# A change to a kernel

A Trainium2 kernel in raw Bass. Each change is traced through the code before it is run; then its result is given, and at the end why.

## The inputs

From the reference program:

~~~python
D_MODEL = 2048
BATCH = 1
SEQ = 512
DEPTH = 1
MEM_LEN = 256
A_HEADS = 6
A_HEAD_DIM = 128
A_KV_RANK = 256
IDX_HEADS = 16
IDX_DIM = 64
TOPK_MAX = 256
Q_BLOCK = 128
B_HEADS = 12
B_KV_HEADS = 2
B_HEAD_DIM = 64
WINDOW = 128
BAND_BLOCK = 128
C_HEADS = 4
C_HEAD_DIM = 128
NUM_BUCKETS = 32
MAX_DISTANCE = 128
EPS = 1e-6
A_WIDTH = A_HEADS * A_HEAD_DIM
B_WIDTH = B_HEADS * B_HEAD_DIM
B_KV_WIDTH = B_KV_HEADS * B_HEAD_DIM
C_WIDTH = C_HEADS * C_HEAD_DIM
N_BRANCH = 3
IN_SIZES = (A_WIDTH, A_KV_RANK, IDX_HEADS * IDX_DIM, IDX_DIM, IDX_HEADS, A_WIDTH,
            B_WIDTH, B_KV_WIDTH, B_KV_WIDTH, B_WIDTH,
            C_WIDTH, C_WIDTH,
            N_BRANCH * D_MODEL)
IN_COLS = sum(IN_SIZES)
HEAD_DIM = 64
MIX_WIDTH = D_MODEL
N_HEADS_A = (MIX_WIDTH // 2) // HEAD_DIM
N_HEADS_B = (MIX_WIDTH // 2) // HEAD_DIM
WIDTH_A = N_HEADS_A * HEAD_DIM
WIDTH_B = N_HEADS_B * HEAD_DIM
IN_WIDTH = 4 * WIDTH_A + 4 * WIDTH_B
T5_MAX_DISTANCE = 1024
GRID_W = 64
NA_ROWS = 8
def setup_inputs(seed=0):
    out = dict(first_inputs(seed))
    for name, value in second_inputs(seed + 1).items():
        if name != "x":
            out[name + "_2"] = value
    return out
def setup_inputs(seed=0):
    import zlib
    import numpy as np
    out = dict(_drawn_inputs(seed))
    spreads = {}
    factors = {'norm_g': 4.299,
     'kv_norm_g': 8.0,
     'idx_k_ln_g': 7.492,
     'idx_k_ln_b': 8.0,
     'q_norm_a': 8.0,
     'k_norm_a': 8.0,
     'q_norm_b': 8.0,
     'k_norm_b': 8.0,
     'sinks_b': 27.52,
     'mem_norm_g': 8.0,
     'q_norm_c': 8.0,
     'k_norm_c': 8.0,
     'gate_bias': 8.0,
     't5_bias_2': 7.757,
     'na_rpb_2': 6.154,
     'ln_bias_2': 2.842}
    for name, (base, spread) in spreads.items():
        noise = np.random.default_rng([zlib.crc32(name.encode()), seed]).standard_normal(out[name].shape)
        drawn = base * np.exp(spread * noise) if base else spread * noise
        out[name] = __import__('jax').numpy.asarray(drawn.astype(out[name].dtype))
    for name, factor in factors.items():
        out[name] = (out[name] * factor).astype(out[name].dtype)
    return out
~~~

## The kernel

This version passes the check below. Parts that the changes do not touch are left out, as marked.

~~~python
from contextlib import ExitStack
import numpy as np
import concourse.bass as bass
from concourse import mybir
F32 = mybir.dt.float32
F32R = mybir.dt.float32r
ACT = mybir.ActivationFunctionType
ALU = mybir.AluOpType
AX = mybir.AxisListType
P = 128
D, T, MEM = 2048, 512, 256
KT = D // P
# ... lines 13 to 28 left out
G_UP, G_WO, G_IN2, G_OUT2 = 52, 60, 68, 100
# ... lines 30 to 94 left out
def build_kernel(nc, wst, xt_in, mem_in, par_in, con_in, pos_in, tab1_in, tab2_in, rpb_in, lng_in, lnb_in, out):
# ... lines 96 to 113 left out
    with ctx:
# ... lines 115 to 322 left out
        def split_hi(act, c, s, early=False):
            act.wait_ge(w_loaded[s], 8 * (c - s) - 16)
            act.wait_ge(chunk_used, c - 3 if early else c - 1)
            act.activation(w_hi[s][:], w_raw[s][:], ACT.Copy).then_inc(hi_ready, 1)
        def split_lo(dve, c, s):
            dve.wait_ge(hi_ready, c + 1)
            dve.tensor_tensor(w_lo[s][:], w_raw[s][:], w_hi[s][:].bitcast(F32), ALU.subtract).then_inc(lo_ready, 1)
# ... lines 330 to 380 left out
        PARTS_1 = ((0, 3), (3, 6), (6, 10), (10, 14), (14, 15), (15, 16))
        PARTS_2 = ((0, 4), (4, 8), (14, 15), (8, 10), (10, 14), (15, 16))
# ... lines 383 to 416 left out
        def _(sp):
# ... lines 418 to 458 left out
            with sp.Fori(G_IQ, G_OUT2 + 1) as g:
# ... lines 460 to 465 left out
            def load_y(n):
                k0, k1 = PARTS_2[Y_LOADS[n]]
                sp.dma_start(o_raw[:, k0:k1, :], y_d[k0:k1].rearrange("n p t -> p n t")).then_inc(y_loaded[n], 16)
            sp.wait_ge(chunk_used, 2 * G_OUT2 - 1)
# ... lines 470 to 473 left out
            last_weights(2 * G_OUT2 + 2)
            sp.wait_ge(chunk_used, 2 * G_OUT2)
# ... lines 476 to 479 left out
            for c in range(2 * G_OUT2 + 3, 2 * N_GROUPS):
# ... lines 481 to 494 left out
        def _(pe):
# ... lines 496 to 797 left out
            def up_group(j, first=False):
                for s in range(2):
                    chunk_ready(pe, 2 * j + (2 * G_UP + s))
                    for kt in range(CK):
                        k = CK * s + kt
                        if first:
                            parts_split(pe, k, PARTS_1, 0)
# ... lines 805 to 930 left out
            def y_split(pe, k):
                for n, (k0, k1) in enumerate(PARTS_2):
                    if k == k0:
                        pe.wait_ge(oh_s, len(PARTS_1) + n + 1)
                        pe.wait_ge(olo_s, len(PARTS_1) + n + 1)
# ... lines 936 to 947 left out
            def early_products(c, kts):
                if 0 in kts:
                    chunk_ready(pe, 2 * G_OUT2 + c)
# ... lines 951 to 967 left out
            def out_group(n_out, s):
# ... lines 969 to 979 left out
                for c in range(4):
# ... lines 981 to 990 left out
                    if not early:
                        chunk_ready(pe, 2 * G_OUT2 + 4 * n_out + c)
# ... lines 993 to 997 left out
            for b in range(TB):
# ... lines 999 to 1004 left out
                for c in range(4):
                    if b == 0:
                        chunk_ready(pe, 2 * G_OUT2 + 12 + c)
# ... lines 1008 to 1015 left out
        def _(act):
# ... lines 1017 to 1079 left out
            split_hi(act, 8, 0, early=True)
            act.wait_ge(rs_s, 3)
            act.activation(ssk[:, 8:16], ssk[:, 0:8], ACT.Sqrt).then_inc(rt_s, 1)
            split_hi(act, 9, 1, early=True)
# ... lines 1084 to 1087 left out
            for c in (9, 10, 11):
                if c > 9:
                    split_hi(act, c, c % 2)
                for i in range(4 * (c - 8), 4 * (c - 8) + 4):
                    tr_hi(i)
            split_hi(act, 12, 0)
            act.wait_ge(w_loaded[1], 16 * 5)
            copy(ik_hi_w[:], w_raw[1][:]).then_inc(hi_ready, 1)
            def hi2(g):
                split_hi(act, 2 * g + 1, 1)
                split_hi(act, 2 * g + 2, 0)
# ... lines 1099 to 1111 left out
            split_hi(act, 14, 0)
# ... lines 1113 to 1128 left out
            split_hi(act, 2 * G_IQ, 0)
            kv_out(1)
            split_hi(act, 2 * G_IQ + 1, 1)
# ... lines 1132 to 1137 left out
            split_hi(act, 2 * G_IQ + 2, 0)
            root(4, 24)
            split_hi(act, 2 * G_IQ + 3, 1)
            iq_out(G_IQ, 0)
            split_hi(act, 2 * G_IQ + 4, 0)
            root(5, 8)
            split_hi(act, 2 * G_IQ + 5, 1)
            iq_out(G_IQ + 1, 1)
            split_hi(act, 2 * G_IQ + 6, 0)
            split_hi(act, 2 * G_IQ + 7, 1)
            iq_out(G_IQ + 2, 0)
            split_hi(act, 2 * G_IQ + 8, 0)
# ... lines 1150 to 1182 left out
            def idx_act(i, last=False):
                for par in range(2):
                    g, t = 2 * i + (G_MIX + par), 2 * i + par
                    for e in range(2):
# ... lines 1187 to 1192 left out
                        split_hi(act, 2 * g + (1 + e), 1 - e)
# ... lines 1194 to 1234 left out
            def mix_item(kind, it0, i, par, last=False):
                it = 2 * i + (it0 + par)
                g = 2 * i + (G_MIX + 6 + it0 + par)
                for hs in range(4):
                    if hs == 0:
                        split_hi(act, 2 * g + 1, 1)
                    att_act(kind, it, hs, params[:, bass.ds(4 * i + (PAR["sink"][0] + 2 * par), 2)] if kind == "B" else None, last)
                    if hs == 2:
                        split_hi(act, 2 * g + 2, 0)
                if last:
                    act.wait_ge(o_ready, 18)
                    for p in range(2):
                        part_hi(PARTS_1, p, 1)
                mix_out(g, i, par, 6 + it0)
            for kind, it0, n in (("B", 2, ITEMS_B), ("C", 8, ITEMS_C), ("A", 12, ITEMS_A)):
                with act.Fori(0, n // 2 - (kind == "A")) as i:
                    for par in range(2):
                        mix_item(kind, it0, i, par)
            for par in range(2):
                mix_item("A", 12, ITEMS_A // 2 - 1, par, last=(par == 1))
            for p in range(2, 4):
                part_hi(PARTS_1, p, 1)
            split_hi(act, 2 * G_UP + 1, 1)
            for p in range(4, 6):
                part_hi(PARTS_1, p, 1)
            def up_hi_out(j):
                act.wait_ge(up_ch, 5 * j + 5)
                copy(act_a[0][:, bass.ds(2 * j, 2), :], m_acc[:], scale=0.5).then_inc(up_hi, 1)
            split_hi(act, 2 * G_UP + 2, 0)
            up_hi_out(0)
            with act.Fori(1, 8) as j:
                hi2(j + G_UP)
                up_hi_out(j)
            with act.Fori(0, 4) as i:
                for s in range(2):
                    g = 2 * i + (G_WO + s)
                    hi2(g)
                    act.wait_ge(x1f_s, 4 * i + (2 * s + 6))
                    copy(act_b[0][:, bass.ds(4 * i + 2 * s, 2), :], stage[s][:]).then_inc(x1h_s, 1)
            def exp2(kind, step, cc):
                u, w = unit_of(step, cc), 512 if kind == "A2" else 256
                slot, off = at2(kind, cc)
                for e in range(2):
                    pr = prob[:, 2 * slot + e, off:off + w]
                    act.wait_ge(m2_ready, 2 * u + (e + 1))
                    act.activation(pr, pr, ACT.Exp, bias=nmx[:, cc, e:e + 1], accum_out=rs[:, cc, e:e + 1]).then_inc(e2_ready, 1)
            def last_hi(k, par):
                act.wait_ge(o2_ready, k + 1)
                copy(act_b[0][:, k, :], o_st[par][:]).then_inc(oh_s, 1)
            def y_hi(p):
                k0, k1 = PARTS_2[p]
                act.wait_ge(y_loaded[Y_LOADS.index(p)], 32)
                copy(act_b[0][:, k0:k1, :], o_raw[:, k0:k1, :]).then_inc(oh_s, 1)
            def pair_step(step, par, kind, before, new, final=False):
                for cc in range(4):
                    g = 2 * step + (G_IN2 + cc // 2)
                    if kind:
                        split_hi(act, 2 * g + (cc % 2 + 1), 1 - cc % 2)
                        if cc % 2 == 0:
                            for c in (cc, cc + 1):
                                exp2(kind, step, c)
                    if new:
                        if not kind:
                            split_hi(act, 2 * g + (cc % 2 + 1), 1 - cc % 2)
                        if cc == 1:
                            summed(g)
                            dst, src = q_rows(new, qkvg[1 - par][0][:], bank[0][:])
                            copy(dst, src)
                            dst, src = q_rows(new, q_raw[new == "N2"][:], bank[0][:])
                            copy(dst, src).then_inc(ev_act, 1)
                        elif cc == 3:
                            if final:
                                for p in range(2):
                                    y_hi(p)
                            summed(g)
                            if not (isinstance(step, int) and step == 0):
                                act.wait_ge(ev_dve, evac_dve(step - 1, 1))
                            act.activation(th_2[:, par, :], bank[in2_banks(kind, cc)[1]][:], ACT.Tanh, scale=0.5).then_inc(ev_act, 1)
            pair_step(0, 1, None, None, "A2")
            pair_step(1, 0, "A2", None, "A2")
            with act.Fori(0, 3) as i:
                pair_step(2 * i + 2, 1, "A2", "A2", "A2")
                pair_step(2 * i + 3, 0, "A2", "A2", "A2")
            pair_step(8, 1, "A2", "A2", "N2")
            pair_step(9, 0, "M2", "A2", "N2")
            with act.Fori(0, 2) as i:
                pair_step(2 * i + 10, 1, "M2", "M2", "N2")
                pair_step(2 * i + 11, 0, "M2", "M2", "N2")
            pair_step(14, 1, "M2", "M2", "N2")
            pair_step(15, 0, "M2", "M2", "N2", final=True)
            split_hi(act, 2 * G_OUT2 + 1, 1)
            for c in range(4):
                exp2("M2", 16, c)
            last_hi(14, 0)
# ... lines 1329 to 1334 stand in the diff
                act.wait_ge(w_loaded[c % 2], 8 * (2 * G_OUT2 + c - c % 2) - 16)
                act.wait_ge(chunk_used, 2 * G_OUT2 + (12 if c == 15 else 11))
                act.activation(last_hi_w[c - 12][:], w_raw[c % 2][:], ACT.Copy).then_inc(hi_ready, 1)
            def rows_out(n_out):
                for c in range(1 if n_out else 3, 5):
# ... lines 1340 to 1346 stand in the diff
                        last_split_hi(c)
                act.wait_ge(chunk_used, 2 * G_OUT2 + 4 * n_out + 4)
                for b in range(2):
                    last = copy(z[:, b, 512 * n_out:512 * n_out + 512], bank[4 * (n_out % 2) + b][:])
                last.then_inc(ev_act, 1)
            for n_out in range(3):
                rows_out(n_out)
            for b in range(TB):
                act.wait_ge(ln_e, b + 1)
                act.activation(ssk[:, b:b + 1], rsk[:, b:b + 1], ACT.Sqrt).then_inc(rt2_s, 1)
        @block.vector
        def _(dve):
            for first, n in ((l_ready, 8), (m_ready, 8), (p_ready, 8), (pt_dve, 4), (o_ready, 2), (i_acc, 6),
                             (up_ev, 3), (up_lo, 1), (x1f_s, 4), (ev_dve, 4)):
                dve.sem_inc(first, n)
            def scaled(dst, src, by):
                return dve.tensor_scalar(dst, src, by, None, ALU.mult)
            dve.wait_ge(par_s, 16)
            def mem_lo(m, halves=(0, 1)):
                for n in halves:
                    dve.wait_ge(mh_s, 2 * m + n + 1)
                    dve.scalar_tensor_tensor(out=mem_t[1][:, 2 * m + n, :], in0=mem_raw[:, m, n * MEM:(n + 1) * MEM],
                                             scalar=pcol("mem_g", 2 * m + n), in1=mem_t[0][:, 2 * m + n, :].bitcast(F32),
                                             op0=ALU.mult, op1=ALU.subtract).then_inc(ml_s, 1)
            def first_split_lo(c, kt):
                cols = slice(512 * kt, 512 * kt + 512)
                dve.wait_ge(first_hi if kt < 3 else hi_ready, 3 * c + kt + 1 if kt < 3 else c + 1)
                dve.tensor_tensor(lo_m[c][:, cols], raw_m[c][:, cols], hi_m[c][:, cols].bitcast(F32), ALU.subtract)\
                    .then_inc(first_lo if kt < 3 else lo_ready, 1)
            def mem_out(kv):
                dve.wait_ge(chunk_used, 4 * kv + 4)
                dve.wait_ge(rs_s, 2)
                scaled((mem_kn, mem_vn)[kv][:, 0, :], bank[2 * kv][:], rstd[:, 0:1]).then_inc(ev_dve, 1)
            def rows_copied(jobs):
                for n in jobs:
                    _, _, a, b, dst = BIAS_JOBS[n]
                    dve.wait_ge(pb_s, n - n % 2 + 2)
                    dve.tensor_copy(dst, bank[n % 4][0:dst.shape[0], 0:b - a]).then_inc(pe_s, 1)
            def tr_scale(i):
                dve.wait_ge(rbc_s, 1)
                if i >= 2:
                    dve.wait_ge(tt_s, i - 1)
                    dve.wait_ge(tl_s, i - 1)
                dve.scalar_tensor_tensor(out=tr_h[i % 2][:], in0=x_raw[:, i, :], scalar=pcol("norm_g", i),
                                         in1=rbc[:], op0=ALU.mult, op1=ALU.mult).then_inc(th_s, 1)
            def tr_lo(i):
                dve.wait_ge(tt_s, i + 1)
                dve.tensor_tensor(act_a[1][:, i, :], tr_h[i % 2][:], act_a[0][:, i, :].bitcast(F32), ALU.subtract)\
                    .then_inc(tl_s, 1)
            for c in range(4):
                for kt in range(4):
                    mem_lo(2 * c + kt // 2, (kt % 2,))
                    first_split_lo(c, kt)
            def mem_split_lo(c):
                dve.wait_ge(hi_ready, c + 1)
                dve.tensor_tensor(lo_m[c % 4][:], raw_m[c % 4][:], hi_m[c % 4][:].bitcast(F32), ALU.subtract).then_inc(lo_ready, 1)
            mem_split_lo(4)
            mem_split_lo(5)
            dve.wait_ge(sq_used, 4)
            dve.tensor_copy(row_sums[0][:], bank[6][:, 0:256]).then_inc(rows_s, 1)
            mem_split_lo(6)
            dve.wait_ge(stm_s, 1)
            dve.tensor_scalar(ssq[:, 0:4], bank[5][:, 0:4], 1.0 / D, EPS, ALU.mult, ALU.add).then_inc(rs_s, 1)
            mem_split_lo(7)
            dve.wait_ge(rt_s, 1)
            dve.reciprocal(rstd[:, 0:4], ssq[:, 4:8]).then_inc(rs_s, 1)
            mem_out(0)
            dve.wait_ge(sq_used, 12)
            dve.tensor_copy(row_sums[1][:], bank[7][:, 0:256]).then_inc(rows_s, 1)
            dve.wait_ge(stx_s, 1)
            dve.tensor_scalar(ssk[:, 0:8], bank[5][:, 8:16], 1.0 / D, EPS, ALU.mult, ALU.add).then_inc(rs_s, 1)
            dve.wait_ge(rt_s, 2)
            dve.reciprocal(rsk[:, 0:8], ssk[:, 8:16]).then_inc(rs_s, 1)
            dve.wait_ge(rs_s, 4)
            for b in range(TB):
                last = scaled(rdiag[:, b, :], ident, rsk[:, 2 * b:2 * b + 1])
            last.then_inc(rd_s, 1)
            split_lo(dve, 8, 0)
            dve.wait_ge(rb_s, 1)
            dve.tensor_copy(rbc[:], bank[7][:]).then_inc(rbc_s, 1)
            tr_scale(0)
            for i in range(KT):
# ... lines 1429 to 1433 left out
                if i == 1:
                    split_lo(dve, 9, 1)
                if i == 2:
                    mem_out(1)
                if i in (6, 10):
                    split_lo(dve, 9 + i // 4, (9 + i // 4) % 2)
# ... lines 1440 to 1446 left out
            split_lo(dve, 12, 0)
# ... lines 1448 to 1454 left out
            def lo2(g):
                split_lo(dve, 2 * g + 1, 1)
                split_lo(dve, 2 * g + 2, 0)
# ... lines 1458 to 1484 left out
            split_lo(dve, 14, 0)
            dve.wait_ge(sp_h, 1)
            dve.tensor_tensor(ckv_t[1][:], ckv_f[:], ckv_t[0][:].bitcast(F32), ALU.subtract).then_inc(sp_l, 1)
            split_lo(dve, 15, 1)
# ... lines 1489 to 1513 left out
            split_lo(dve, 2 * G_IQ, 0)
            kv_out(1, range(1, TB))
            split_lo(dve, 2 * G_IQ + 1, 1)
# ... lines 1517 to 1543 left out
            split_lo(dve, 2 * G_IQ + 2, 0)
            key_sums(range(TB))
            means(24, P)
            split_lo(dve, 2 * G_IQ + 3, 1)
# ... lines 1548 to 1556 left out
            split_lo(dve, 2 * G_IQ + 4, 0)
# ... lines 1558 to 1564 left out
            split_lo(dve, 2 * G_IQ + 5, 1)
# ... lines 1566 to 1572 left out
            split_lo(dve, 2 * G_IQ + 6, 0)
            keys_out((0, 1))
            split_lo(dve, 2 * G_IQ + 7, 1)
            iq_out(G_IQ + 2, 0)
            split_lo(dve, 2 * G_IQ + 8, 0)
# ... lines 1578 to 1600 left out
            for s in range(2):
                split_lo(dve, 2 * (G_Q + s) + 1, 1)
                if s == 0:
                    mem_keys_out()
                split_lo(dve, 2 * (G_Q + s) + 2, 0)
# ... lines 1606 to 1637 left out
            def idx_dve(i, last=False):
                for par in range(2):
                    g, t = 2 * i + (G_MIX + par), 2 * i + par
                    for e in range(2):
# ... lines 1642 to 1649 left out
                        split_lo(dve, 2 * g + (1 + e), 1 - e)
# ... lines 1651 to 1734 left out
            def mix_item(kind, it0, i, par, last=False):
# ... lines 1736 to 1744 left out
                for hs in range(4):
                    att_dve(kind, it, hs, lambda: split_lo(dve, 2 * g + 1, 1), last, **kw)
                    if hs == 2:
                        split_lo(dve, 2 * g + 2, 0)
# ... lines 1749 to 1778 left out
            def part_lo(parts, p, before):
                k0, k1 = parts[p]
                dve.wait_ge(oh_s, before + p + 1)
                dve.tensor_tensor(act_b[1][:, k0:k1, :], o_raw[:, k0:k1, :], act_b[0][:, k0:k1, :].bitcast(F32),
                                  ALU.subtract).then_inc(olo_s, 1)
            for p in range(4):
                part_lo(PARTS_1, p, 0)
            split_lo(dve, 2 * G_UP + 1, 1)
            for p in range(4, 6):
                part_lo(PARTS_1, p, 0)
            def up_out(j):
# ... lines 1790 to 1795 left out
                if not (isinstance(j, int) and j == 0):
                    split_lo(dve, 2 * g + 1, 1)
# ... lines 1798 to 1801 left out
                split_lo(dve, 2 * g + 2, 0)
# ... lines 1803 to 1887 left out
                        last = dve.scalar_tensor_tensor(
                            out=ov, in0=bank[O_BANK][:, P * cb:P * cb + P].rearrange("p (r c) -> p r c", c=16),
                            scalar=0.5, in1=gv, op0=ALU.mult, op1=ALU.mult)
                last.then_inc(o2_ready, 1)
            def last_lo(k, par, n):
                dve.wait_ge(oh_s, len(PARTS_1) + n)
                dve.tensor_tensor(act_b[1][:, k, :], o_st[par][:], act_b[0][:, k, :].bitcast(F32), ALU.subtract)\
                    .then_inc(olo_s, 1)
            def beat_dve(kind, before, step, cc, par, split):
                if cc % 2 == 0:
                    if cc == 0 and kind == "A2":
                        dve.wait_ge(b2_loaded[par], bias2_count(step, par))
                    elif cc == 0:
                        dve.wait_ge(nb_ready, 2 * step - 16)
                    for c in (cc, cc + 1):
                        soft2_a(kind, step, c, par)
                    split()
                    for c in (cc, cc + 1):
                        soft2_b(kind, step, c)
                        if kind == "A2" or c % 2:
                            flip2(kind, step, c)
                else:
                    if before == ("A2" if cc == 1 else "M2"):
                        gated2(before, step - 1, 1 - par)
                    split()
            def pair_step(step, par, kind, before, new, final=False):
                for cc in range(4):
                    g = 2 * step + (G_IN2 + cc // 2)
                    split = lambda: split_lo(dve, 2 * g + (cc % 2 + 1), 1 - cc % 2)
                    if kind:
                        beat_dve(kind, before, step, cc, par, split)
                    if new:
                        if not kind:
                            split()
                        if cc == 1:
                            summed(g)
                            q_l, k_l = qk_lo(new, 1 - par)
                            q_h, k_h = qkvg[1 - par][0:2]
                            if new == "A2" and isinstance(step, int) and step == 0:
                                for s in range(2):
                                    dve.wait_ge(x1_out[s], 80)
                            dve.tensor_scalar(k_h[:], bank[1][:], HD2 ** -0.5, None, ALU.mult).then_inc(x1h_s, 1)
                            dve.wait_ge(x1h_s, step + 11)
                            dve.scalar_tensor_tensor(out=k_l[:], in0=bank[1][:], scalar=HD2 ** -0.5, in1=k_h[:].bitcast(F32),
                                                     op0=ALU.mult, op1=ALU.subtract).then_inc(ev_dve, 1)
                            dve.wait_ge(ev_act, evac_act(step, 0))
                            dve.tensor_tensor(q_l[:], q_raw[new == "N2"][:], q_h[:].bitcast(F32), ALU.subtract)\
                                .then_inc(x1l_s, 1)
                        elif cc == 3:
                            if final:
                                part_lo(PARTS_2, 0, len(PARTS_1))
                            summed(g)
                            if not (isinstance(step, int) and step < 2):
                                dve.wait_ge(v2_stored, 64 * step - 64)
                                dve.nop(nofuse=True)
                            dst, src = qkvg[1 - par][2][:], bank[in2_banks(kind, cc)[0]][:]
                            if new == "N2":
                                dst, src = dst.rearrange("p (w r c) -> p w r c", w=2, r=8), src.rearrange("p (r w c) -> p w r c", w=2, r=8)
                            dve.transpose(dst, src)
                            dve.wait_ge(ev_act, evac_act(step, 1))
                            if kind == "M2":
                                dve.wait_ge(o2_ready, step - 1)
                            dve.scalar_tensor_tensor(out=qkvg[1 - par][3][:], in0=th_2[:, par, :], scalar=1.0,
                                                     in1=bank[in2_banks(kind, cc)[1]][:], op0=ALU.add,
                                                     op1=ALU.mult).then_inc(ev_dve, 1)
            pair_step(0, 1, None, None, "A2")
            pair_step(1, 0, "A2", None, "A2")
            with dve.Fori(0, 3) as i:
                pair_step(2 * i + 2, 1, "A2", "A2", "A2")
                pair_step(2 * i + 3, 0, "A2", "A2", "A2")
            pair_step(8, 1, "A2", "A2", "N2")
            pair_step(9, 0, "M2", "A2", "N2")
            with dve.Fori(0, 2) as i:
                pair_step(2 * i + 10, 1, "M2", "M2", "N2")
                pair_step(2 * i + 11, 0, "M2", "M2", "N2")
            pair_step(14, 1, "M2", "M2", "N2")
            pair_step(15, 0, "M2", "M2", "N2", final=True)
            dve.wait_ge(nb_ready, 16)
            for cc in range(2):
                soft2_a("M2", 16, cc, 1)
# ... lines 1968 to 1983 stand in the diff
            def last_split_lo(c):
                dve.wait_ge(hi_ready, 2 * G_OUT2 + c + 1)
# ... lines 1986 to 1992 stand in the diff
                    for c in range(13, 16):
                        last_split_lo(c)
                dve.wait_ge(chunk_used, 2 * G_OUT2 + 4 * n_out + 4)
                cols = slice(512 * n_out, 512 * n_out + 512)
                for b in range(2, TB):
                    last = dve.tensor_copy(z[:, b, cols], bank[4 * (n_out % 2) + b][:])
                last.then_inc(ev_dve, 1)
                dve.wait_ge(ev_dve, EV_DVE_OUT + n_out + 1)
                dve.wait_ge(ev_act, EV_ACT_OUT + n_out + 1)
                for b in range(TB):
                    last = dve.bn_stats(st_z[:, b, 6 * n_out:6 * n_out + 6], z[:, b, cols])
                last.then_inc(st_s, 1)
            for n_out in range(3):
                rows_out(n_out)
            dve.wait_ge(ln_loaded, 32)
            for b in range(TB):
                dve.wait_ge(blk_done, b + 1)
                dve.bn_stats(st_z[:, b, 18:24], bank[4 + b][:]).then_inc(st_s, 1)
                dve.wait_ge(st_s, b + 4)
                dve.bn_aggr(mv[:, b, :], st_z[:, b, :]).then_inc(ln_s, 1)
                dve.wait_ge(ln_s, 2 * b + 1)
                dve.tensor_scalar(rsk[:, b:b + 1], mv[:, b, 1:2], LN_EPS, None, ALU.add).then_inc(ln_e, 1)
                dve.scalar_tensor_tensor(out=z[:, b, 0:1536], in0=z[:, b, 0:1536], scalar=mv[:, b, 0:1],
                                         in1=ln_g[:, 0:1536], op0=ALU.subtract, op1=ALU.mult)
                dve.scalar_tensor_tensor(out=z[:, b, 1536:2048], in0=bank[4 + b][:], scalar=mv[:, b, 0:1],
                                         in1=ln_g[:, 1536:2048], op0=ALU.subtract, op1=ALU.mult).then_inc(ln_m, 1)
                dve.wait_ge(rt2_s, b + 6)
                dve.reciprocal(rsk[:, b:b + 1], ssk[:, b:b + 1]).then_inc(ln_s, 1)
                dve.wait_ge(ln_s, 2 * b + 2)
                dve.wait_ge(ln_m, b + 1)
                for c0, c1 in OUT_PIECES[b]:
                    dve.scalar_tensor_tensor(out=z[:, b, c0:c1], in0=z[:, b, c0:c1], scalar=rsk[:, b:b + 1],
                                             in1=ln_b[:, c0:c1], op0=ALU.mult, op1=ALU.add).then_inc(ln_v, 1)
        @block.gpsimd
        def _(pool):
            pool.memset(warm[:], 0.0).then_inc(warm_s, 1)
            pool.wait_ge(ev_act, 5)
            pool.wait_ge(ev_dve, 6)
            for h in range(HEADS_C):
                pool.dma_start(v_d[6 + h, :, 0:256].rearrange("p (b c) -> p b c", c=P),
                               mem_vn[:, :, h * P:(h + 1) * P]).then_inc(kst_v, 16)
            for n, done in enumerate(staged_out + o_out + x1_out + y_out):
                pool.dma_start(first_d[n:n + 1, :], con_in[n:n + 1, 0:16]).then_inc(done, 16)
            def bias_rows(dst, src):
                pool.dma_start(dst.ap(), src.unsqueeze(1).to_broadcast(list(dst.shape))).then_inc(brow_out, 16)
            pool.wait_ge(ev_dve, 7)
            for j in range(ITEMS_B):
                pool.dma_start(v_d[j].rearrange("p (b c) -> p b c", c=P),
                               bkv_n[:, :, 64 + 64 * (j // 3):192 + 64 * (j // 3)]).then_inc(kst_v, 16)
            pool.wait_ge(kv_act, 8)
            pool.wait_ge(kv_dve, 8)
            for h in range(HEADS_A):
                pool.dma_start(v_d[10 + h].rearrange("p (b c) -> p b c", c=P),
                               v_nat[:, :, h * P:(h + 1) * P]).then_inc(kst_v, 16)
            def tiles(dst, i):
                return dst[bass.ds(i, 2)].rearrange("n p t -> p n t")
            def iq_store(g):
                pool.wait_ge(ev_act, g)
                pool.wait_ge(ev_dve, g)
                pool.dma_start(iq_d[2 * (g - G_IQ):2 * (g - G_IQ) + 2].rearrange("n p t -> p n t"), stage[g % 2][:])\
                    .then_inc(staged_out[g % 2], 16)
            pool.wait_ge(pe_s, 6)
            iq_store(G_IQ)
            bias_rows(rows_a, rows_1a[:])
            pool.wait_ge(sp_o, 3)
            for j in range(ITEMS_B):
                pool.dma_start(k_d[j], kt_b[:, j // 3, :]).then_inc(kst_k, 16)
            iq_store(G_IQ + 1)
            bias_rows(rows_b, rows_1b[:])
            iq_store(G_IQ + 2)
            bias_rows(rows_2d, rows_2[:])
            pool.wait_ge(sp_o, 7)
            for h in range(HEADS_A):
                pool.dma_start(k_d[10 + h], kt_a[:, h, :]).then_inc(kst_k, 16)
            iq_store(G_IQ + 3)
            bias_rows(rows_n, rpb_in.rearrange("h r c -> h (r c)"))
            pool.wait_ge(sp_o, 8)
            for h in range(HEADS_C):
                pool.dma_start(k_d[6 + h, :, 0:256], kt_c[:, h, :]).then_inc(kst_k, 16)
            pool.wait_ge(kst_v, 256)
# ... lines 2073 to 2162 left out
            for p in range(4):
                load_part(o_d, PARTS_1, p)
# ... lines 2165 to 2167 left out
            load_part(o_d, PARTS_1, 4)
            pool.wait_ge(o_out[1], 144)
            load_part(o_d, PARTS_1, 5)
# ... lines 2171 to 2299 left out
            for n_out in range(2, 4):
                pool.wait_ge(chunk_used, 2 * G_OUT2 + 4 * n_out - 4)
# ... lines 2302 to 2353 left out
~~~

## The check

Each version is built for the chip and then run in the instruction-level simulator with its race detector on. The run must end, and the outputs must be finite and agree with the reference within bounds. A version can fail by a data race, a semaphore race, a deadlock, NaN or inf, wrong values, a read of memory that it has not written, or a refusal by the build. The simulator fills memory that was never written with NaN and refuses most reads of bytes that still belong to an earlier tile.

## Change 1, to the kernel above

~~~diff
--- before.py
+++ after.py
@@ -1329,6 +1329,7 @@
             y_hi(3)
             y_hi(4)
             split_hi(act, 2 * G_OUT2 + 2, 0)
+            split_hi(act, 2 * G_OUT2 + 3, 1)
             last_hi(15, 1)
             act.drain().then_inc(barrier, 1)
             def last_split_hi(c):
@@ -1340,7 +1341,7 @@
                     if c == 3:
                         act.wait_ge(xr_loaded[(n_out + 1) % 2], 16 * ((n_out + 1) // 2) + 80)
                         copy(xw[(n_out + 1) % 2][:], xw[(n_out + 1) % 2][:], scale=ALPHA).then_inc(x1_scaled, 1)
-                    if 4 * n_out + c < 13:
+                    if 4 * n_out + c < 13 and n_out + c > 3:
                         split_hi(act, 2 * G_OUT2 + 4 * n_out + c, c % 2)
                 if n_out == 2:
                     for c in range(13, 16):
@@ -1968,16 +1969,17 @@
             split_lo(dve, 2 * G_OUT2 + 1, 1)
             for cc in range(2, 4):
                 soft2_a("M2", 16, cc, 1)
+            part_lo(PARTS_2, 1, len(PARTS_1))
             for cc in range(4):
                 soft2_b("M2", 16, cc)
                 if cc % 2:
                     flip2("M2", 16, cc)
-            part_lo(PARTS_2, 1, len(PARTS_1))
             gated2("M2", 15, 0)
             last_lo(14, 0, 3)
             part_lo(PARTS_2, 3, len(PARTS_1))
             part_lo(PARTS_2, 4, len(PARTS_1))
             split_lo(dve, 2 * G_OUT2 + 2, 0)
+            split_lo(dve, 2 * G_OUT2 + 3, 1)
             gated2("M2", 16, 1)
             last_lo(15, 1, 6)
             dve.drain().then_inc(barrier, 1)
@@ -1986,7 +1988,7 @@
                 dve.tensor_tensor(last_lo_w[c - 12][:], w_raw[c % 2][:], last_hi_w[c - 12][:].bitcast(F32),
                                   ALU.subtract).then_inc(lo_ready, 1)
             def rows_out(n_out):
-                for c in range(1 if n_out else 3, 5):
+                for c in range(1 if n_out else 4, 5):
                     if 4 * n_out + c < 13:
                         split_lo(dve, 2 * G_OUT2 + 4 * n_out + c, c % 2)
                 if n_out == 2:
~~~

### Trace

1. The hunks, in order:
- ACT tail: adds `split_hi(act, 2 * G_OUT2 + 3, 1)` before `last_hi(15, 1)`. It touches w_raw[1], w_hi[1], hi_ready, w_loaded[1], chunk_used.
- ACT `rows_out`: the guard gains `and n_out + c > 3`. It decides which chunks ACT splits.
- DVE tail: `part_lo(PARTS_2, 1, ...)` moves ahead of the `soft2_b` loop (act_b[1][:, 4:8], oh_s, olo_s). `split_lo(dve, 2 * G_OUT2 + 3, 1)` is added before `gated2("M2", 16, 1)` (w_lo[1], lo_ready).
- DVE `rows_out`: for n_out 0 the range starts at 4 instead of 3.

2. The added ACT split has c = 2*100 + 3 = 203, s = 1. It waits `act.wait_ge(w_loaded[s], 8 * (c - s) - 16)`, which is 1600, and `chunk_used, c - 1`, which is 202. So chunk 201, the previous owner of w_hi[1], must be finished by PE. Is that possible before `last_hi(15, 1)` and the barrier? Output chunks hold four k tiles (16 over c = 0..3), so chunk 201 would use tiles 4 to 7, which is part 1 of `PARTS_2`. That part does not depend on tile 15. PE's placement of `early_products` and SP's loop body at 481 to 494 are left out, so whether chunk 201 and the load of chunk 203 come this early is not shown. No data cycle is visible here, and the question stays open.

3. The moved `part_lo(PARTS_2, 1, 6)` waits `dve.wait_ge(oh_s, before + p + 1)`, which is 8. ACT performs `y_hi(0)` and `y_hi(1)` in `pair_step(15, ..., final=True)`, giving 7 and 8, before its own step-16 work. `part_lo(PARTS_2, 0, ...)` has raised olo_s to 7, and this one raises it to 8 before `last_lo(14, 0, 3)` raises it to 9. The order against `PARTS_2` is kept: (0,4), (4,8), (14,15). The operands are those of the old call. This closes on `if k == k0:` with `olo_s, len(PARTS_1) + n + 1`.

4. The added `split_lo` for 203 waits hi_ready at 204, supplied by the added ACT split. DVE's order around it is 202, 203, then `gated2`. For n_out 0, DVE's new range is c = 4 only, so it continues with chunk 204. DVE neither skips nor repeats a chunk: 203, 204, then n_out 1 with c = 1..4 giving 205 to 208, then n_out 2 with c = 1..4 giving 209 to 212, and `last_split_lo` 213 to 215.

5. Does ACT follow the same sequence? Its loop is still `for c in range(1 if n_out else 3, 5)`, with guard `4 * n_out + c < 13 and n_out + c > 3`.
- n_out 0, c = 3: 0 + 3 > 3 is false, so 203 is skipped, as intended, since it moved up. c = 4: true, so 204 is split.
- n_out 1, c = 1: 1 + 1 = 2, false, so chunk 205 is skipped. c = 2: 3 > 3 is false, so chunk 206 is skipped. c = 3: true, 207. c = 4: true, 208.
- n_out 2, c = 1: 3 > 3 is false, so 209 is skipped. c = 2..4: 210 to 212.
The guard adds n_out rather than 4 * n_out, so three further chunks lose their high half.

6. What happens at the first omission? Each split adds 1 to hi_ready in chunk order, so after 204 it is 205. `split_lo` for 205 on DVE waits `dve.wait_ge(hi_ready, c + 1)`, which is 206. ACT finishes n_out 0 once chunk_used reaches 204, does its copies, and enters n_out 1. It passes c = 1 and 2 with nothing issued. At c = 3 it waits for xr_loaded, scales xw, and then meets `split_hi` for 207: `act.wait_ge(chunk_used, c - 1)` is 206, so chunk 205 must have been used.

7. Can chunk 205 be used? PE calls `chunk_ready(pe, 2 * G_OUT2 + 4 * n_out + c)` with 205 before its products. The body of `chunk_ready` is left out, but the halves it stands for are made by ACT and DVE, counted in hi_ready and lo_ready. lo_ready stops at 205 because DVE is held on hi_ready 206. The only next hi_ready increment is ACT's 207, held on chunk_used 206. That closes a cycle: ACT waits for PE, PE for ACT and DVE, DVE for ACT. The engines' queues are in order, so none can move past its wait.

8. Could another increment lift hi_ready? The later ones, chunk 208, n_out 2 and `last_split_hi`, stand behind the blocked ACT wait. No earlier surplus exists, since 203 was added once and removed once. The suspicion is confirmed.

9. Ranking: the certain fault is the missing split of 205, on every schedule, before any output is complete. If the open point in step 2 fails, it is a wait that is never met as well, so the same class. The moved `part_lo` shows no fault. The forecast is a hang in the second output group.

Verdict before the run: it deadlocks (chance of passing: 2 in 100).

### Result

The version deadlocked.

~~~text
DeadlockException: Deadlock detected!
simulate(): machine quiescent with 11 timeline(s) still parked — deadlock:
  Core 0: ACT waits for SP, SP waits for DVE, DVE waits for ACT.
  The program has branches, so an instruction said to be still to come may never run.
  Core 0: ACT is stuck at I-10584 (EventSemaphore, just before kernel.py:326): w_loaded1 (Sem101) is 1616 and must be >= 1632. SP I-319 (DMACopy, kernel.py:465) would add 16, but SP is stuck at it; 4 more instructions would add to it.
  Core 0: SP is stuck at I-319 (DMACopy, kernel.py:465): lo_ready (Sem105) is 205 and must be >= 206. DVE I-14165 (TensorTensor, kernel.py:329) would add 1, but DVE is stuck at it; 10 more instructions would add to it.
  Core 0: DVE is stuck at I-14165 (TensorTensor, kernel.py:329): hi_ready (Sem104) is 205 and must be >= 206. ACT I-10585 (Activation, kernel.py:326) would add 1, but comes 1 instruction after I-10584, where ACT is stuck; 7 more instructions would add to it.
  Core 0: PL is stuck at I-15469 (EventSemaphore, just bef
~~~

## Trying a fix

Steps 5 to 7 found it: the guard drops chunk 205. DVE's hi_ready 206 is 205's split; ACT's w_loaded1 1632 is 207's, a wait before step 6's chunk_used; SP needs lo_ready 206. The guard must omit 203 alone, so it needs `4 * n_out`.

~~~diff
--- before.py
+++ after.py
@@ -1342,5 +1342,5 @@
                         act.wait_ge(xr_loaded[(n_out + 1) % 2], 16 * ((n_out + 1) // 2) + 80)
                         copy(xw[(n_out + 1) % 2][:], xw[(n_out + 1) % 2][:], scale=ALPHA).then_inc(x1_scaled, 1)
-                    if 4 * n_out + c < 13 and n_out + c > 3:
+                    if 4 * n_out + c < 13 and 4 * n_out + c > 3:
                         split_hi(act, 2 * G_OUT2 + 4 * n_out + c, c % 2)
                 if n_out == 2:
~~~

With `4 * n_out + c > 3`, ACT skips only 203 and splits 204 to 212, the sequence DVE already follows, so hi_ready and lo_ready advance together again. The run reached hi_ready 205 and lo_ready 205, so the early split of 203 did not block. No count or space is added. The remaining risk is a race or wrong value in the moved `part_lo` or the early split that the deadlock hid; nothing printed points to one. Chance of passing: 90 in 100.

The patched version passed the check.

The run confirms that the guard was the whole failure here; the patched version was not run on a chip. The patch cures the fault: ACT again makes the high halves of chunks 205, 206 and 209, which restores the three increments of `hi_ready` that the faulty guard had dropped. It gives up nothing of the change: the early split of 203 and the moved `part_lo` stay, though no run tested either alone. Starting ACT's range at 4 for group 0 would also skip the scaling under `if c == 3:`.

## Why change 1 failed

A wait for a count needs increments that add up to that count and that do not themselves depend on the wait. The rule comes from the code's counts: each `split_hi` adds 1, and `split_lo` waits for `c + 1`. Before the change both loops had the same range and the same bound, `4 * n_out + c < 13`, so ACT and DVE split the same chunks. A chip would hang too (not run), since the Trainium skill's page "Debugging Trainium Hangs" lists unsatisfiable semaphore waits as a cause of hangs.

The trace in hindsight. The forecast was right, and step 5 decided it by running the guard for every group.

Step 7 is false at "held on chunk_used 206": ACT stops one wait earlier, at `w_loaded[1]`, which stands first in the printed `split_hi`; step 6 passes over that wait. Step 7's cycle "ACT waits for PE, PE for ACT and DVE" is also not the reported one, which runs ACT, SP, DVE and leaves PE out. SP's wait on `lo_ready` is in left-out lines, and step 7 rested partly on the left-out `chunk_ready`.

Step 2's open question is settled: `hi_ready` reached 205, so the early split of chunk 203 ran, and the patched version keeps it.

To carry over. When a split is hoisted out of a loop shared by several groups, evaluate the skip guard for every group and compare the chunk list with that of the engine waiting on its counter. Then read the stalled helper's waits in order to name the first one that blocks.
